# A change to a kernel

A Trainium2 kernel in raw Bass. Each change is traced through the code before it is run; then its result is given, and at the end why.

## The inputs

From the reference program:

~~~python
D_MODEL = 1024
BATCH = 1
SEQ = 512
DEPTH = 2
GRID_W = 64
CTX_LEN = 256
GDN_DK = 128
GDN_DV = 128
GDN_W = D_MODEL // 2
GDN_HEADS = GDN_W // GDN_DV
FNET_W = D_MODEL // 4
FNET_GROUPS = 4
FNET_GDIM = FNET_W // FNET_GROUPS
CONV_W = D_MODEL // 4
CONV_GROUPS = 4
MIX_W = GDN_W + FNET_W + CONV_W
SHORT_CONV = 3
CONV_K = 31
CHUNK = 64
QKV_OFF = 0
Z_OFF = 3 * GDN_W
A_OFF = Z_OFF + GDN_W
B_OFF = A_OFF + 2 * GDN_HEADS
F_OFF = B_OFF + 2 * GDN_HEADS
C_OFF = F_OFF + FNET_W
IN_W = C_OFF + 2 * CONV_W
PEER_HEADS = 8
PEER_NKEYS = 128
PEER_EXPERTS = PEER_NKEYS * PEER_NKEYS
PEER_TOPK = 16
PEER_DQ = 256
PEER_DH = PEER_DQ // 2
PEER_BLOCK = 128
EPS = 1e-6
NEG = -1e30
kernel_name = "hybrid_gdn_fnet_conformer_peer_dit"
_drawn_inputs = setup_inputs
def setup_inputs(seed: int = 0) -> dict:
    key = jax.random.key(seed)
    ks = jax.random.split(key, 24)
    D = D_MODEL
    nrm = lambda k, shape, s: jax.random.normal(k, shape, jnp.float32) * s
    dt = jnp.exp(jax.random.uniform(ks[11], (DEPTH, 2, GDN_HEADS), jnp.float32,
                                    math.log(1e-3), math.log(1e-1)))
    return {
        "x": nrm(ks[0], (BATCH, SEQ, D), 1.0),
        "c": nrm(ks[1], (BATCH, D), 1.0),
        "ctx": nrm(ks[2], (BATCH, CTX_LEN, D), 1.0),
        "c_ctx": nrm(ks[3], (D,), 1.0),
        "w_mod": nrm(ks[4], (DEPTH, D, 6 * D), 0.5 * D ** -0.5),
        "b_mod": nrm(ks[5], (DEPTH, 6 * D), 0.01),
        "norm1": 1.0 + nrm(ks[6], (DEPTH, D), 0.02),
        "norm2": 1.0 + nrm(ks[7], (DEPTH, D), 0.02),
        "w_in": nrm(ks[8], (DEPTH, D, IN_W), D ** -0.5),
        "conv_qkv": nrm(ks[9], (DEPTH, SHORT_CONV, 3 * GDN_W), SHORT_CONV ** -0.5),
        "a_log": jnp.log(jax.random.uniform(ks[10], (DEPTH, 2, GDN_HEADS), jnp.float32, 1.0, 16.0)),
        "dt_bias": dt + jnp.log(-jnp.expm1(-dt)),
        "gdn_norm": 1.0 + nrm(ks[12], (DEPTH, GDN_DV), 0.02),
        "dw_w": nrm(ks[13], (DEPTH, CONV_K, CONV_W), CONV_K ** -0.5),
        "dw_b": nrm(ks[14], (DEPTH, CONV_W), 0.02),
        "gn_w": 1.0 + nrm(ks[15], (DEPTH, CONV_W), 0.02),
        "gn_b": nrm(ks[16], (DEPTH, CONV_W), 0.02),
        "w_out": nrm(ks[17], (DEPTH, MIX_W, D), MIX_W ** -0.5),
        "peer_wq": nrm(ks[18], (DEPTH, D, PEER_HEADS * PEER_DQ), D ** -0.5),
        "peer_keys": nrm(ks[19], (DEPTH, PEER_HEADS, 2, PEER_NKEYS, PEER_DH), PEER_DH ** -0.5),
        "peer_u": nrm(ks[20], (DEPTH, PEER_EXPERTS, D), D ** -0.5),
        "peer_v": nrm(ks[21], (DEPTH, PEER_EXPERTS, D), 1.0),
        "final_norm": 1.0 + nrm(ks[22], (D,), 0.02),
    }
def setup_inputs(seed=0):
    import zlib
    import numpy as np
    out = dict(_drawn_inputs(seed))
    spreads = {}
    factors = {'c_ctx': 2.688,
     'gdn_norm': 3.255,
     'dw_b': 2.849,
     'gn_w': 3.179,
     'gn_b': 3.343,
     'final_norm': 2.821}
    for name, (base, spread) in spreads.items():
        noise = np.random.default_rng([zlib.crc32(name.encode()), seed]).standard_normal(out[name].shape)
        drawn = base * np.exp(spread * noise) if base else spread * noise
        out[name] = __import__('jax').numpy.asarray(drawn.astype(out[name].dtype))
    for name, factor in factors.items():
        out[name] = (out[name] * factor).astype(out[name].dtype)
    return out
~~~

## The kernel

This version passes the check below. Parts that the changes do not touch are left out, as marked.

~~~python
import concourse.bass as bass
from concourse import mybir
from contextlib import ExitStack, contextmanager
FP32 = mybir.dt.float32
U32 = mybir.dt.uint32
ALU = mybir.AluOpType
ACT = mybir.ActivationFunctionType
AXX = mybir.AxisListType.X
P = 128
D = 1024
KD = D // P
SEQ, CTX = 512, 256
T = SEQ + CTX
NT = T // P
NC = CTX // P
DEPTH = 2
GRID_W = 64
H = 4
GW = H * P
CHUNK = 64
IN_W = 4 * GW + 4 * H + 256 + 512
Z_OFF, A_OFF = 3 * GW, 4 * GW
F_OFF = A_OFF + 4 * H
C_OFF = F_OFF + 256
NQKV = 3 * GW // P
TAPS, CONV_K = 3, 31
HALO = CONV_K // 2
PH, NKEYS, TOPK = 8, 128, 16
HP = 2 * PH
SLOTS = PH * TOPK
EPS = 1e-6
LEVELS = [1, 2, 4, 8, 16, 32]
# ... lines 33 to 42 left out
class Kit:
    def c(self, name):
        at = CONSTS.index(name) * P
        return self.cst[:, at:at + P]
    def packed(self, name):
        at = PACKED_AT + PACKED.index(name) * 2 * CHUNK
        return self.cst[:, at:at + 2 * CHUNK].rearrange("p (d n) -> p d n", d=2)
    def c2(self, name):
        at = CONSTS.index(name) * P
        return self.cst[:, at:at + 2 * P]
# ... lines 53 to 61 left out
def phase(nc, kit, *names, gathers=0, in_flight=False):
    with ExitStack() as st:
        kit.phases += 1
        sems = [st.enter_context(nc.semaphore(f"{n}_{kit.phases}")) for n in names]
# ... lines 66 to 76 left out
    def link(ins):
        count[0] += 1
        ins.then_inc(sem, 1)
        eng.wait_ge(sem, count[0])
# ... lines 81 to 88 left out
    at = r * MOD_COLS + j * MOD_N
    return kit.b_mod[L:L + 1, at:at + MOD_N]
def mod_store(kit, L, r, j):
    at = r * MOD_COLS + j * MOD_N
# ... lines 93 to 95 left out
        last = nc.tensor.matmul(kit.ps[32 * j:32 * j + 2, bank, :], kit.condT[:, k, :],
                                piece[:, j * MOD_N:(j + 1) * MOD_N], start=k == 0, stop=k == KD - 1)
    return last
ND = 6 * D // P
DOT_RING = 4
# ... lines 101 to 104 left out
def begin(nc, kit, hT, spare, ahead):
    COND = 32
    with ExitStack() as mem, phase(nc, kit, "const_in", "prm_in", "cond_in", "cols_in", "cond_blank", "cond_silu", "cond_ready",
# ... lines 108 to 112 left out
        x_in, w_in = ins[:NT], ins[NT:]
        sb = lambda name, shape: mem.enter_context(nc.sbuf_tensor(f"begin{name}", shape, FP32))
# ... lines 115 to 123 left out
        ps = kit.ps
# ... lines 125 to 226 left out
HELD_RING = 6
HELD_DIAGS = 3
HELD_A_CHUNK = 6
HELD_A_ROW = 5
# ... lines 231 to 234 left out
        self.nc, self.kit = nc, kit
# ... lines 236 to 269 left out
    def dve(self, dve, n):
        for g in range(self.dots, self.dots + n):
            row = self.rows[g % HELD_RING][:, 0:D]
            dve.wait_ge(self.e_in[g % HELD_RING], 16 * (g // HELD_RING + 1))
            self.nc.vector.tensor_tensor_reduce(out=row, in0=row, in1=self.h, scale=1.0, scalar=0.0, op0=ALU.mult,
                                                op1=ALU.add, accum_out=self.act_v[:, g:g + 1]).then_inc(self.dotted, 1)
            if g >= 2:
                self.add(dve, g - 2)
        self.dots += n
# ... lines 279 to 326 left out
def projection(nc, kit, L, first, hT, qkvT, zs, ab, fT, acc, w, w_in):
    NCV, NFN = 4, 2
    chunks = projection_chunks()
    whole = lambda c: first == 0 or NCV + H <= c < NCV + NQKV
    segments = lambda c: ((0, CTX), (CTX, T)) if whole(NCV + c) else ((CTX, T),)
    ROWS = SEQ // GRID_W
    W = GRID_W + 2 * HALO
    RING = PJ_RING
    NF = len(chunks)
    NU = 2 * H
    with ExitStack() as mem, phase(nc, kit, "mod_in", "mod_prod", "mod_rows", "mod_bias_in", "mod_stored", "wz_in", "proj_ready", "proj_read", "p_ready",
# ... lines 338 to 344 left out
        sb = lambda n, s: mem.enter_context(nc.sbuf_tensor(f"pj{n}_{L}", s, FP32))
# ... lines 346 to 352 left out
        at = KD * ZA
# ... lines 354 to 357 left out
        aT = kit.arena[:, at + 4 * T:at + 6 * T].rearrange("p (c n) -> p c n", c=2)
        gT = kit.arena[:, at + 6 * T:at + 8 * T].rearrange("p (c n) -> p c n", c=2)
# ... lines 360 to 365 left out
        lat = sb("lat", [P, 2, ROWS, W])
        ctx = sb("ctx", [P, 2, CTX + 2 * HALO])
        ps = kit.ps
        with nc.Block() as block:
# ... lines 370 to 466 left out
            def _(act):
                def evacuate(c, out, func):
                    act.wait_ge(proj_ready, c + 1)
                    b = 2 * (c % 2)
                    if whole(c):
                        nc.scalar.activation(out[:, 0:CTX], ps[:, b + 1, 0:CTX], func)
                    nc.scalar.activation(out[:, CTX:T], ps[:, b, 0:SEQ], func).then_inc(proj_read, 1)
                def silu(c):
                    act.wait_ge(y_ready, c + 1)
                    cols = slice(segments(c)[0][0], T)
                    nc.scalar.activation(qkvT[:, c, cols], yT[:, c % 2, cols], ACT.Silu).then_inc(y_used, 1)
# ... lines 478 to 508 left out
                for t in range(NT):
                    act.wait_ge(proj_ready, NF + t + 1)
# ... lines 511 to 515 left out
                    if t == NT - 2:
                        act.wait_ge(dots_turned, 1)
                        nc.scalar.activation(next_rows[0:len(DOTS), :], ps[0:len(DOTS), 1, 0:P], ACT.Copy).then_inc(dots_copied, 1)
            @block.vector
            def _(dve):
                link = linker(dve, dve_step)
                def dots(a, b):
                    for n in range(a, b):
                        m, s = DOTS[n]
                        part = dot_rows[:, n % DOT_RING, :]
# ... lines 526 to 529 left out
                def pad(c):
                    dve.wait_ge(padded, 2)
                    dve.wait_ge(proj_read, NCV)
                    link(nc.vector.tensor_tensor(lat[:, c, :, HALO:HALO + GRID_W],
                                                 aT[:, c, CTX:T].rearrange("p (r w) -> p r w", w=GRID_W),
                                                 gT[:, c, CTX:T].rearrange("p (r w) -> p r w", w=GRID_W), ALU.mult))
                    if first == 0:
                        link(nc.vector.tensor_tensor(ctx[:, c, HALO:HALO + CTX], aT[:, c, 0:CTX], gT[:, c, 0:CTX],
                                                     ALU.mult))
# ... lines 539 to 553 left out
                for c in range(NQKV):
                    tap = lambda j: kit.prm[:, PRM["conv"] + j * NQKV + c:PRM["conv"] + j * NQKV + c + 1]
                    p, y = pT[:, c % 2, :], yT[:, c % 2, :]
                    dve.wait_ge(proj_read, NCV + c + 1)
# ... lines 558 to 570 left out
                    if c == KD - 1:
                        dve.wait_ge(mod_bias_in, 32 * MOD_GROUPS)
                        dve.wait_ge(mod_prod, KD)
                        for j in range(MOD_GROUPS):
                            part = row[32 * j:32 * j + 2, :]
                            nc.vector.tensor_tensor(part, part, ps[32 * j:32 * j + 2, 6, :], ALU.add).then_inc(mod_rows, 1)
                    for n in range(c * TAPS_EACH, min((c + 1) * TAPS_EACH, 2 * CONV_K)):
                        if n % CONV_K == 0:
                            pad(n // CONV_K)
                        tap_rows(n // CONV_K, n % CONV_K)
                    dots(DOTS_FIRST + DOTS_EACH * c, DOTS_FIRST + DOTS_EACH * (c + 1))
                dots(DOTS_FIRST + DOTS_EACH * NQKV, len(DOTS))
# ... lines 583 to 585 left out
                dve.wait_ge(root_turned, 1)
                nc.vector.reciprocal(kit.gw[:, 0, 0:NT * NU], ps[:, 0, 0:NT * NU])
            @block.gpsimd
            def _(pool):
                if first:
                    nc.gpsimd.memset(qkvT[:, 0:H, 0:CTX], 0.0).then_inc(blank, 1)
                nc.gpsimd.memset(lat[:], 0.0).then_inc(padded, 1)
# ... lines 593 to 596 left out
                nc.gpsimd.memset(pick[:, 0, NU - 1:NU], float(P)).then_inc(padded, 1)
                nc.gpsimd.memset(pick[:, 1, NU - 1:NU], 1.0).then_inc(padded, 1)
# ... lines 599 to 618 stand in the diff
        lat = kit.arena[:, PL_FREE + 2 * D:PL_FREE + 2 * D + 2 * ROWS * W].rearrange("p (c r w) -> p c r w", c=2, r=ROWS)
        ZA = GW + 4 * H
        ZH = ZA // 2
        two = lambda at: kit.arena[:, at:at + 2 * SEQ].rearrange("p (c n) -> p c n", c=2)
# ... lines 623 to 628 stand in the diff
        row_eps = kit.arena[:, at + NU * P + 4 * NU:at + NU * P + 4 * NU + 1]
        ps = kit.ps
        with nc.Block() as block:
            @block.sync
            def _(sp):
                for t in range(NL):
                    sp.dma_start(hT[:, :, t * P:(t + 1) * P], h_d[t].rearrange("p (k n) -> p k n", k=KD)
                                 ).then_inc(h_in, 16)
                for c, off in enumerate(chunks):
                    if c == RING:
                        sp.wait_ge(held.row_saved, 16)
# ... lines 640 to 646 stand in the diff
                pe.wait_ge(h_in, 16 * NL)
                for c in range(NF):
                    pe.wait_ge(w_in[c % RING], 16 * (c // RING + 1))
                    if c >= 2:
                        pe.wait_ge(proj_read, c - 1)
                    b = 2 * (c % 2)
                    for k in range(KD):
                        last = nc.tensor.matmul(ps[:, b, :], w[:, c % RING, k, :], hT[:, k, :],
                                                start=k == 0, stop=k == KD - 1)
                        if k == KD - 1:
# ... lines 657 to 662 stand in the diff
                            pe.wait_ge(padded, 6)
                        pe.wait_ge(sq_ready, q + 1)
                        one = pick[:, int(q >= H), NU - 1 - q:2 * NU - 1 - q]
# ... lines 666 to 671 stand in the diff
                    if t >= 2:
                        pe.wait_ge(rows_ready, t - 1)
                    for k in range(KD):
# ... lines 675 to 681 left out
                        if k in (1, 2, 4, 5, 7):
                            held.pe(pe, 1)
                    if t == 1:
                        pe.wait_ge(proj_read, NF)
                        for i in range(NL):
                            last = nc.tensor.matmul(ps[:, 0, i * NU:(i + 1) * NU], root[0:NU, i * P:(i + 1) * P],
                                                    kit.c("ident")[0:NU, 0:NU], start=True, stop=True)
                        last.then_inc(root_turned, 1)
            @block.scalar
            def _(act):
                def evacuate(c, out, func):
                    act.wait_ge(proj_ready, c + 1)
                    nc.scalar.activation(out, ps[:, 2 * (c % 2), :], func).then_inc(proj_read, 1)
                def silu(c):
                    act.wait_ge(y_ready, c + 1)
                    nc.scalar.activation(qkvT[:, c, CTX:T], yT[:, c % 2, :], ACT.Silu).then_inc(y_used, 1)
                def square(c):
                    act.wait_ge(y_used, c + 1)
                    if c >= 2:
                        act.wait_ge(sum_ready, c - 1)
# ... lines 702 to 716 stand in the diff
                    if 0 <= n < NU:
                        square(n)
                act.wait_ge(sum_ready, NU)
                act.wait_ge(padded, 6)
                nc.scalar.activation(root[0:NU, :], ps[0:NU, 4, :], ACT.Sqrt, bias=row_eps[0:NU, :]
# ... lines 722 to 727 stand in the diff
                    nc.scalar.activation(ab[:, NC + t, :], ps[:, 7 - 2 * (t % 2), GW - ZH:ZH], ACT.Copy
                                         ).then_inc(rows_ready, 1)
            @block.vector
# ... lines 731 to 739 stand in the diff
                    out, src = acc[:, c, :].rearrange("p (r w) -> p r w", w=GRID_W), lat[:, c, :, j:j + GRID_W]
                    if j == 0:
                        link(nc.vector.tensor_scalar(out, src, tap, bias, ALU.mult, ALU.add))
                    else:
# ... lines 744 to 763 stand in the diff
                    held.dve(dve, 1)
                    link(nc.vector.scalar_tensor_tensor(out=y[:, 1:SEQ], in0=p[:, 0:SEQ - 1], scalar=tap(0),
                                                        in1=y[:, 1:SEQ], op0=ALU.mult, op1=ALU.add))
                    nc.vector.scalar_tensor_tensor(out=y[:, 0:SEQ - 1], in0=p[:, 1:SEQ], scalar=tap(2),
                                                   in1=y[:, 0:SEQ - 1], op0=ALU.mult, op1=ALU.add
                                                   ).then_inc(y_ready, 1)
                    for i, m in enumerate(range(n * TAPS_EACH, (n + 1) * TAPS_EACH)):
                        if i in (0, 2, 3, 5):
# ... lines 772 to 778 stand in the diff
            @block.gpsimd
            def _(pool):
                nc.gpsimd.memset(lat, 0.0).then_inc(padded, 1)
# ... lines 782 to 787 left out
                held.gathers(pool, SLOTS)
                held.all_landed(pool)
PL_FT = KD * (GW + 4 * H) + 8 * SEQ
PL_SPREAD = PL_FT + 4 * SEQ
PL_FREE = PL_SPREAD + 2 * H * P + 64
def gates(nc, dve, link, v, ab, gate, alog, dt, arg_ready, exp_ready, e_alog, rows_in):
    G = 2 * H
    wide = lambda a: a[:, None, :].to_broadcast([P, ab.shape[1], G])
    dve.wait_ge(rows_in, 32)
    link(nc.vector.tensor_tensor(v[:, 0], ab[:, :, 0:G], wide(dt[:]), ALU.add))
    link(nc.vector.tensor_scalar(v[:, 3], v[:, 0], -1.0, None, ALU.mult))
    nc.vector.tensor_tensor(v[:, 1], v[:, 0], v[:, 3], ALU.max).then_inc(arg_ready, 1)
    dve.wait_ge(exp_ready, 2)
# ... lines 801 to 808 left out
    link(nc.vector.scalar_tensor_tensor(out=v[:, 7], in0=v[:, 7], scalar=2.0, in1=v[:, 5],
                                        op0=ALU.mult, op1=ALU.mult))
    link(nc.vector.scalar_tensor_tensor(out=v[:, 7], in0=v[:, 0], scalar=0.0, in1=v[:, 7],
                                        op0=ALU.max, op1=ALU.add))
    dve.wait_ge(e_alog, 1)
    nc.vector.scalar_tensor_tensor(out=gate[:, :, 0:G], in0=v[:, 7], scalar=-1.0, in1=wide(alog[:]),
                                   op0=ALU.mult, op1=ALU.mult)
def branches_beside_context(nc, kit, L, fT, acc, mixT, qkvT, ab, gate, yacc):
    NU = H
    NK = 2 * H
# ... lines 819 to 837 stand in the diff
        wa = kit.arena[:, at:at + 5 * KD * P].rearrange("p (c k n) -> p c k n", c=5, k=KD)
        wb = sb("wb", [P, 3, KD, P])
        w = lambda c: wa[:, c] if c < 5 else wb[:, c - 5]
# ... lines 841 to 847 stand in the diff
        pT, yT = sb("p", [P, 2, CTX]), sb("y", [P, 2, CTX])
        at += 5 * KD * P
        sq = kit.arena[:, at:at + 2 * CTX].rearrange("p (c n) -> p c n", c=2)
        at += 2 * CTX
        v = kit.arena[:, at:at + 8 * NL * G].rearrange("p (a t g) -> p a t g", a=8, t=NL)
# ... lines 853 to 856 left out
        ps = kit.ps
        ident = kit.c("ident")
        two = lambda a: a.rearrange("p (b n) -> p b n", b=2)
        with nc.Block() as block:
            @block.sync
# ... lines 862 to 870 stand in the diff
                sp.dma_start(alog[:], kit.a_log[L:L + 1].rearrange("l d h -> l (d h)").broadcast_to([P, G])
                             ).then_inc(alog_in, 16)
# ... lines 873 to 889 stand in the diff
                        pe.wait_ge(hT_ready, t)
                    for k in range(KD):
                        last = nc.tensor.transpose(ps[:, 1 + 2 * (k // 4), (k % 4) * P:(k % 4 + 1) * P],
                                                   hb[:, t, k * P:(k + 1) * P], ident)
                    last.then_inc(turned, 1)
# ... lines 895 to 916 stand in the diff
                    for k in range(KD):
# ... lines 918 to 920 left out
                for c in range(NK):
                    pe.wait_ge(w_in[c], 16)
                    if c >= 2:
                        pe.wait_ge(proj_read, c - 1)
# ... lines 925 to 936 left out
                pe.wait_ge(dev_ready, 2)
# ... lines 938 to 943 left out
            def _(dve):
# ... lines 945 to 952 left out
                dve.wait_ge(gate_in, 16)
                link(nc.vector.tensor_tensor(moved, moved, gate_c, ALU.mult))
                dve.wait_ge(x_in, 16)
                nc.vector.tensor_tensor(xb[:, 1, :], xb[:, 1, :], moved, ALU.add).then_inc(x_ready, 1)
                dve.wait_ge(rows_in, 48)
                link(nc.vector.scalar_tensor_tensor(out=sc, in0=sc, scalar=1.0, in1=gain, op0=ALU.add, op1=ALU.mult))
                dve.wait_ge(x_ready, 1)
                dve.wait_ge(ss_ready, NC)
                nc.vector.tensor_scalar(ss[:, 1, :], ss[:, 0, :], 1.0 / D, EPS, ALU.mult, ALU.add).then_inc(ms_ready, 1)
                dve.wait_ge(root_ready, 1)
# ... lines 963 to 968 left out
                def conv(c):
                    tap = lambda j: kit.prm[:, PRM["conv"] + j * NQKV + H + c:PRM["conv"] + j * NQKV + H + c + 1]
                    p, y = pT[:, c % 2, :], yT[:, c % 2, :]
                    dve.wait_ge(proj_read, c + 1)
# ... lines 973 to 979 left out
                def normed(c):
                    dve.wait_ge(dev_ready, c + 1)
                    link(nc.vector.reciprocal(csq[:, c, :], csq[:, c, :]))
                    nc.vector.tensor_tensor(acc[:, c, :], acc[:, c, :], csq[:, c, :], ALU.mult).then_inc(norm_ready, 1)
                for c in range(NK):
                    conv(c)
                    if c == 1:
                        dve.wait_ge(ab_ready, NC)
                        gates(nc, dve, link, vc, ab[:, 0:NC, :], gate[:, 0:NC, :], alog, dt, arg_ctx, exp_ctx, e_alog,
                              alog_in)
# ... lines 990 to 992 left out
                nc.vector.reciprocal(lengths_of(kit)[:, 0:NC, NU:2 * NU],
# ... lines 994 to 1011 stand in the diff
                act.wait_ge(ss_ready, 1)
                row_square(1)
                for c in range(2):
                    act.wait_ge(var_ready, c + 1)
                    nc.scalar.activation(csq[:, c, :], ps[:, 2 * c, :], ACT.Sqrt, bias=kit.eps[:, 0:1]).then_inc(dev_ready, 1)
                act.wait_ge(ms_ready, 1)
                nc.scalar.activation(ss[:, 2, :], ss[:, 1, :], ACT.Sqrt).then_inc(root_ready, 1)
                act.wait_ge(alog_in, 32)
                nc.scalar.activation(alog[:], alog[:], ACT.Exp).then_inc(e_alog, 1)
                def hT_copy(t):
                    act.wait_ge(turned, t + 1)
                    nc.scalar.activation(hT[:, :, t * P:(t + 1) * P].rearrange("p (b k) n -> p b k n", b=2),
                                         ps[:, 1:4:2, :].rearrange("p b (k n) -> p b k n", n=P), ACT.Copy
                                         ).then_inc(hT_ready, 1)
                hT_copy(0)
                act.wait_ge(arg_ready, 1)
# ... lines 1028 to 1036 stand in the diff
                act.wait_ge(ab_ready, NC)
                nc.scalar.activation(gate[:, 0:NC, G:2 * G], ab[:, 0:NC, G:2 * G], ACT.Sigmoid).then_inc(exp_ctx, 1)
                def silu(c):
                    act.wait_ge(y_ready, c + 1)
                    nc.scalar.activation(qkvT[:, H + c, 0:CTX], yT[:, c % 2, :], ACT.Silu).then_inc(y_used, 1)
# ... lines 1042 to 1046 left out
                for c in range(NK):
# ... lines 1048 to 1050 left out
                    nc.scalar.activation(pT[:, c % 2, :], ps[:, 1 + 2 * (c % 2), 0:CTX], ACT.Copy).then_inc(proj_read, 1)
                    if c == 2:
                        act.wait_ge(arg_ctx, 1)
                        nc.scalar.activation(vc[:, 2], vc[:, 1], ACT.Exp, scale=-1.0).then_inc(exp_ctx, 1)
                    if c >= 1:
                        silu(c - 1)
# ... lines 1057 to 1063 left out
                    if c in (5, 6):
                        act.wait_ge(norm_ready, c - 4)
# ... lines 1066 to 1075 left out
def branches(nc, kit, L, first, fT, acc, mixT, ab, gate):
    G = 2 * H
    RING = KD - 1
# ... lines 1079 to 1082 left out
    with ExitStack() as mem, phase(nc, kit, "rows_in", "e_alog", "arg_ready", "exp_ready", "dft_in", "mean_ready",
# ... lines 1084 to 1090 left out
        sb = lambda n, s: mem.enter_context(nc.sbuf_tensor(f"cf{n}_{L}", s, FP32))
        sq = sb("sq", [P, 2, T - lo])
        dft_l = sb("dftl", [P, 4, 2, SEQ])
        dft_c = sb("dftc", [P, 2, 2, CTX])
        half = sb("half", [P, NT * 4 * P]).rearrange("p (t c s n) -> p t c s n", t=NT, c=2, s=2)
        alog = sb("alog", [P, G])
        dt = sb("dt", [P, G])
        at = RING * MOD_COLS + MOD_N
        v = kit.arena[:, at:at + 8 * (NT - first) * G].rearrange("p (a t g) -> p a t g", a=8, t=NT - first)
        ps = kit.ps
# ... lines 1101 to 1103 left out
        with nc.Block() as block:
            @block.sync
            def _(sp):
                sp.dma_start(alog[:], kit.a_log[L:L + 1].rearrange("l d h -> l (d h)").broadcast_to([P, G])
                             ).then_inc(rows_in, 16)
                sp.dma_start(dt[:], kit.dt_bias[L:L + 1].rearrange("l d h -> l (d h)").broadcast_to([P, G])
                             ).then_inc(rows_in, 16)
                for s in range(2):
                    sp.dma_start(dft_l[:, :, s, :], kit.dft_l[s].rearrange("(t p) n -> p t n", p=P)
                                 ).then_inc(dft_in, 16)
                    sp.dma_start(dft_c[:, :, s, :], kit.dft_c[s].rearrange("(t p) n -> p t n", p=P)
                                 ).then_inc(dft_in, 16)
                if L == 0:
                    sp.wait_ge(dft_in, 64)
# ... lines 1118 to 1130 left out
            def _(dve):
# ... lines 1132 to 1142 left out
                for c in range(2):
                    dve.wait_ge(root_ready, c + 1)
# ... lines 1145 to 1147 left out
                if L == 0:
                    dve.wait_ge(mod_bias_in, 32 * MOD_GROUPS)
                    dve.wait_ge(mod_prod, KD)
                    for j in range(MOD_GROUPS):
                        part = row[32 * j:32 * j + 2, :]
# ... lines 1153 to 1233 left out
def gdn_tiles(nc, kit, L, first, hT, qkvT, gate, kt, us, wT, qkd, decs, dts):
# ... lines 1235 to 1237 left out
    NL = len(LEVELS) - 1
# ... lines 1239 to 1247 left out
        sb = lambda n, s: mem.enter_context(nc.sbuf_tensor(f"gd{n}_{L}", s, FP32))
# ... lines 1249 to 1263 left out
        ps = kit.ps
# ... lines 1265 to 1555 left out
def gdn_scan(nc, kit, L, first, hT, qkvT, kt, us, wT, qkd, decs, dts, o):
# ... lines 1557 to 1563 left out
    with ExitStack() as mem, phase(nc, kit, "zeroed", "v_ready", "s_ready", "vo_ready", "vnew_ready", "os_ready",
# ... lines 1565 to 1567 left out
        sb = lambda n, s: mem.enter_context(nc.sbuf_tensor(f"sc{n}_{L}", s, FP32))
# ... lines 1569 to 1572 left out
        part = sb("part", [P, H, P])
        ps = kit.ps
# ... lines 1575 to 1709 left out
        self.nc, self.kit, self.L, self.before = nc, kit, L, before
# ... lines 1711 to 1715 left out
        self.link = linker(nc.vector, dve_step)
# ... lines 1717 to 1777 left out
        nc, link = self.nc, self.link
# ... lines 1779 to 1785 left out
        link(nc.vector.scalar_tensor_tensor(out=h, in0=x, scalar=self.ss[:, 3:4], in1=self.mod[:, 0, :],
                                            op0=ALU.mult, op1=ALU.mult))
# ... lines 1788 to 1790 left out
        nc, link = self.nc, self.link
# ... lines 1792 to 1814 left out
        nc, link, n = self.nc, self.link, heads.stop - heads.start
# ... lines 1816 to 1825 left out
        nc, link, m = self.nc, self.link, SLOTS // parts
# ... lines 1827 to 1842 left out
    def expert_number(self, j, part=0, parts=1):
# ... lines 1844 to 1851 left out
def mix_out(nc, kit, L, tiles, o, mixT, qkvT, zs, z0, w, rows, e_in):
# ... lines 1853 to 1863 left out
    with ExitStack() as mem, phase(nc, kit, "gates_in", "x0", "x1", "sum_sq", "root_sq", "y_ready",
# ... lines 1865 to 1869 left out
        x_in, stored, w_in, wq_in = [x0, x1], [stored0, stored1], [w_a, w_b], [wq_a, wq_b, wq_c, wq_d]
        sb = lambda n, s, t=FP32: mem.enter_context(nc.sbuf_tensor(f"mo{n}_{L}", s, t))
# ... lines 1872 to 1874 left out
        ps = kit.ps
# ... lines 1876 to 2130 left out
        sb = lambda n, s, t=FP32: mem.enter_context(nc.sbuf_tensor(f"pe{n}_{L}", s, t))
# ... lines 2132 to 2145 left out
        ps = kit.ps
# ... lines 2147 to 2475 left out
RING = 8
AHEAD = 7
def backbone(nc, kit, layers=range(DEPTH)):
    kit.phases = 0
    with ExitStack() as mem:
        sb = lambda n, s, t=FP32: mem.enter_context(nc.sbuf_tensor(n, s, t))
        kit.ps = mem.enter_context(nc.psum_tensor("ps", [P, 8, 512], FP32))
        kit.arena = sb("arena", [P, KD * HP * P])
        kit.wq = kit.arena[:, :].rearrange("p (k n) -> p k n", k=KD)
        kit.cst = sb("cst", [P, IOTA_AT + TOPK])
        kit.iota = kit.cst[:, IOTA_AT:]
        kit.eps = sb("eps", [P, 2])
        kit.prms = sb("prm", [P, DEPTH, NPRM])
        kit.condT = sb("condT", [P, KD, 2])
        kit.hc = sb("hc", [P, 2, D])
        kit.eid = sb("eid", [P, 2, SLOTS], U32)
        kit.gw = sb("gw", [P, 2, SLOTS])
        kit.x_d = nc.dram_tensor("x_rows", [T, D], FP32, kind="Internal").ap()
        kit.mod_d = nc.dram_tensor("mod_rows", [DEPTH, 2, 6 * D], FP32, kind="Internal").ap()
        kit.h_d = nc.dram_tensor("h_turned", [NT - NC, P, KD * P], FP32, kind="Internal").ap()
# ... lines 2496 to 2517 left out
        kit.prm = kit.prms[:, 0, :]
        order = list(range(NC, NT)) + list(range(NC))
        zs = low[:, LOW_Z:LOW_Z + NT * GW].rearrange("p (t n) -> p t n", t=NT)
        with nc.sbuf_tensor("fT", [P, 2, T], FP32) as fT, nc.sbuf_tensor("acc", [P, 2, T], FP32) as acc:
            with nc.sbuf_tensor("pjw", [P, PJ_RING, KD, P], FP32) as w, phase(nc, kit, "w0", "w1", "w2") as w_in:
# ... lines 2523 to 2529 left out
        with nc.sbuf_tensor("wide", [P, 8 * D], FP32) as wide, phase(
                nc, kit, *["e%d" % r for r in range(RING)], *["r%d" % r for r in range(HELD_RING)], *HELD_SEMS,
                gathers=RING + HELD_RING) as sems:
            rows = row_ring(wide)
            held_rows = [kit.arena[:, PL_FREE:PL_FREE + 2 * D]] + rows[0:HELD_RING - 1]
            held = HeldTile(nc, kit, 0, NT - 1, sems[RING:], held_rows)
# ... lines 2536 to 2541 left out
            fT, acc = two(PL_FT), two(PL_FT + 2 * SEQ)
            with nc.sbuf_tensor("parts", [P, (3 + HELD_DIAGS) * SLOTS], FP32) as parts:
# ... lines 2544 to 2547 left out
        with nc.sbuf_tensor("wide_last", [P, 8 * D], FP32) as wide, phase(
# ... lines 2549 to 2577 left out
def laid_out(a):
# ... lines 2579 to 2585 left out
    part = lambda lo, hi: w_in[:, :, :, lo:hi].reshape(DEPTH, P, KD * (hi - lo))
# ... lines 2587 to 2594 left out
    kit = Kit()
    kit.x, kit.ctx, kit.cond_t, kit.prm_t, kit.keys_t = a["x"], a["ctx"], a["cond_t"], a["prm_t"], a["keys_t"]
    kit.w_mod, kit.b_mod, kit.norm1, kit.norm2 = a["w_mod"], a["b_mod"], a["norm1"], a["norm2"]
    kit.w_cols, kit.w_z, kit.w_ab = a["w_cols"], a["w_z"], a["w_ab"]
    kit.a_log, kit.dt_bias = a["a_log"], a["dt_bias"]
    kit.gdn_norm, kit.w_out = a["gdn_norm"], a["w_out"]
    kit.peer_wq, kit.experts = a["peer_wq"], a["experts"]
    kit.begin_cols = a["begin_cols"]
    kit.mod_t, kit.mod_bt, kit.cond_rows = a["mod_t"], a["mod_bt"], a["cond_rows"]
    kit.final_norm, kit.consts, kit.dft_l, kit.dft_c = a["final_norm"], a["consts"], a["dft_l"], a["dft_c"]
    kit.out = out
# ... lines 2606 to 2620 left out
~~~

## The check

Each version is built for the chip and then run in the instruction-level simulator with its race detector on. The run must end, and the outputs must be finite and agree with the reference within bounds. A version can fail by a data race, a semaphore race, a deadlock, NaN or inf, wrong values, a read of memory that it has not written, or a refusal by the build. The simulator fills memory that was never written with NaN and refuses most reads of bytes that still belong to an earlier tile.

## Change 1, to the kernel above

~~~diff
--- before.py
+++ after.py
@@ -599,20 +599,21 @@
                 nc.gpsimd.memset(row_eps[0:H, :], EPS * P).then_inc(padded, 1)
 def projection_latents(nc, kit, L, h_d, hT, qkvT, zs, ab, fT, acc, held):
     NCV, NFN = 4, 2
-    chunks = ([C_OFF + c * P for c in range(NCV)] + [c * P for c in range(NQKV)]
-              + [F_OFF + c * P for c in range(NFN)])
+    chunks = ([C_OFF + c * P for c in range(NCV)] + [F_OFF + c * P for c in range(NFN)]
+              + [c * P for c in range(NQKV)])
     ROWS = SEQ // GRID_W
     W = GRID_W + 2 * HALO
     RING = 3
     NF = len(chunks)
     NU = 2 * H
     NL = NT - NC
-    LAG = NCV + 2
+    LAG = NCV + NFN + 2
+    HALF_AT, SEQ_AT = NCV + 2, NCV + 7
     with ExitStack() as mem, phase(nc, kit, "w0", "w1", "w2", "wz_in", "proj_ready", "proj_read", "y_ready", "y_used",
                                    "rows_ready", "padded", "sq_ready", "sum_ready", "root_ready", "root_turned",
-                                   "dve_step", "h_in") as (
+                                   "dve_step", "h_in", "conv_padded", "dft_in", "half_ready", "half_read", "seq_ready", "seq_read") as (
             w0, w1, w2, wz_in, proj_ready, proj_read, y_ready, y_used, rows_ready, padded, sq_ready, sum_ready,
-            root_ready, root_turned, dve_step, h_in):
+            root_ready, root_turned, dve_step, h_in, conv_padded, dft_in, half_ready, half_read, seq_ready, seq_read):
         w_in = [w0, w1, w2]
         sb = lambda n, s: mem.enter_context(nc.sbuf_tensor(f"pl{n}_{L}", s, FP32))
         w = sb("w", [P, RING, KD, P])
@@ -623,6 +624,11 @@
         wz = kit.arena[:, 0:KD * ZA].rearrange("p (k n) -> p k n", k=KD)
         at = KD * ZA
         aT, gT, pT, yT = (two(at + i * 2 * SEQ) for i in range(4))
+        dft_l = kit.arena[:, 0:NL * 2 * SEQ].rearrange("p (t s n) -> p t s n", t=NL, s=2)
+        in_gates = kit.arena[:, at + 2 * SEQ:at + 4 * SEQ]
+        behind = PL_FREE + 2 * D + 2 * ROWS * W
+        half = [part.rearrange("p (t c s n) -> p t c s n", t=2, c=2, s=2)[:, i]
+                for part in (in_gates, kit.arena[:, behind:behind + 8 * P]) for i in range(2)]
         sq, root = aT, kit.arena[:, at + 2 * SEQ:at + 3 * SEQ]
         at = PL_SPREAD
         pick = kit.arena[:, at + NU * P:at + NU * P + 4 * NU].rearrange("p (s n) -> p s n", s=2)
@@ -640,7 +646,12 @@
                     if c >= RING:
                         sp.wait_ge(proj_ready, c - RING + 1)
                     sp.dma_start(w[:, c % RING, :, :], w_chunk(kit, L, off)).then_inc(w_in[c % RING], 16)
-                    if c == NF // 2:
+                    if c == RING:
+                        for s in range(2):
+                            sp.dma_start(dft_l[:, :, s, :], kit.dft_l[s].rearrange("(t p) n -> p t n", p=P)
+                                         ).then_inc(dft_in, 16)
+                    if c == SEQ_AT + NL + 1:
+                        sp.wait_ge(seq_ready, NFN)
                         sp.dma_start(wz, kit.w_z[L].rearrange("p (k n) -> p k n", k=KD)).then_inc(wz_in, 16)
             @block.tensor
             def _(pe):
@@ -657,6 +668,24 @@
                             last.then_inc(proj_ready, 1)
                         if k not in (1, 4):
                             held.pe(pe, 1)
+                    t = c - HALF_AT
+                    for i in range(2 if 0 <= t < NL else 0):
+                        if t == 0:
+                            pe.wait_ge(proj_read, NCV + i + 1)
+                        else:
+                            pe.wait_ge(half_read, 2 * (t - 1) + i + 1)
+                        nc.tensor.matmul(ps[:, 5 + i, 0:2 * P], fT[:, i, t * P:(t + 1) * P], kit.c2("C64"),
+                                         start=True, stop=True).then_inc(half_ready, 1)
+                    t = c - SEQ_AT
+                    if t == 0:
+                        pe.wait_ge(half_read, 2 * NL)
+                        pe.wait_ge(dft_in, 32)
+                    for i in range(2 if 0 <= t < NL else 0):
+                        for s in range(2):
+                            last = nc.tensor.matmul(ps[:, 6 + i, :], half[t][:, i, s, :], dft_l[:, t, s, :],
+                                                    start=(t, s) == (0, 0), stop=(t, s) == (NL - 1, 1))
+                        if t == NL - 1:
+                            last.then_inc(seq_ready, 1)
                     q = c - LAG - 1
                     if 0 <= q < NU:
                         if q == 0:
@@ -666,6 +695,7 @@
                         nc.tensor.matmul(ps[0:NU, 4, :], one, sq[:, q % 2, :], start=q == 0, stop=q == NU - 1
                                          ).then_inc(sum_ready, 1)
                 pe.wait_ge(wz_in, 16)
+                pe.wait_ge(seq_read, NFN)
                 for t in range(NL):
                     if t == 1:
                         pe.wait_ge(root_ready, 1)
@@ -702,15 +732,26 @@
                     nc.scalar.activation(sq[:, c % 2, :], qkvT[:, c, CTX:T], ACT.Square).then_inc(sq_ready, 1)
                 for c in range(NF):
                     held.act(act, HELD_A_CHUNK)
-                    n = c - NCV
-                    if n < 0:
+                    n = c - NCV - NFN
+                    if c < NCV:
                         evacuate(c, (aT if c < 2 else gT)[:, c % 2, :], ACT.Copy if c < 2 else ACT.Sigmoid)
-                    elif n < NQKV:
+                    elif n < 0:
+                        evacuate(c, fT[:, c - NCV, :], ACT.Copy)
+                    else:
                         if n >= 2:
                             act.wait_ge(y_ready, n - 1)
                         evacuate(c, pT[:, n % 2, :], ACT.Copy)
-                    else:
-                        evacuate(c, fT[:, n - NQKV, :], ACT.Copy)
+                    t = c - HALF_AT - 1
+                    if t == 0:
+                        act.wait_ge(conv_padded, 1)
+                    for i in range(2 if 0 <= t < NL else 0):
+                        act.wait_ge(half_ready, 2 * t + i + 1)
+                        nc.scalar.activation(half[t][:, i].rearrange("p s n -> p (s n)"), ps[:, 5 + i, 0:2 * P], ACT.Copy
+                                             ).then_inc(half_read, 1)
+                    if c == SEQ_AT + NL:
+                        for i in range(NFN):
+                            act.wait_ge(seq_ready, i + 1)
+                            nc.scalar.activation(fT[:, i, :], ps[:, 6 + i, :], ACT.Copy).then_inc(seq_read, 1)
                     n = c - LAG
                     if 0 <= n < NQKV:
                         silu(n)
@@ -722,6 +763,8 @@
                                      ).then_inc(root_ready, 1)
                 for t in range(NL):
                     held.act(act, HELD_A_ROW)
+                    if NF + t - LAG < NQKV:
+                        silu(NF + t - LAG)
                     act.wait_ge(proj_ready, NF + t + 1)
                     nc.scalar.activation(zs[:, t, 0:ZH], ps[:, 6 - 2 * (t % 2), 0:ZH], ACT.Silu)
                     nc.scalar.activation(zs[:, t, ZH:GW], ps[:, 7 - 2 * (t % 2), 0:GW - ZH], ACT.Silu)
@@ -731,9 +774,9 @@
             def _(dve):
                 link = linker(dve, dve_step)
                 def pad(c):
-                    link(nc.vector.tensor_tensor(lat[:, c, :, HALO:HALO + GRID_W],
-                                                 aT[:, c, :].rearrange("p (r w) -> p r w", w=GRID_W),
-                                                 gT[:, c, :].rearrange("p (r w) -> p r w", w=GRID_W), ALU.mult))
+                    return nc.vector.tensor_tensor(lat[:, c, :, HALO:HALO + GRID_W],
+                                                   aT[:, c, :].rearrange("p (r w) -> p r w", w=GRID_W),
+                                                   gT[:, c, :].rearrange("p (r w) -> p r w", w=GRID_W), ALU.mult)
                 def tap_rows(c, j):
                     tap = kit.prm[:, PRM["dw"] + 2 * j + c:PRM["dw"] + 2 * j + c + 1]
                     bias = kit.prm[:, PRM["dwb"] + c:PRM["dwb"] + c + 1]
@@ -744,20 +787,21 @@
                         link(nc.vector.scalar_tensor_tensor(out=out, in0=src, scalar=tap, in1=out,
                                                             op0=ALU.mult, op1=ALU.add))
                 TAPS_EACH = -(-2 * CONV_K // NQKV)
-                for c in range(NF):
+                for c in range(NQKV + LAG):
                     n = c - LAG
                     if n < 0:
                         held.dve(dve, HELD_A_CHUNK)
-                        if n == -1:
+                        if c == NCV + 1:
                             dve.wait_ge(padded, 1)
                             dve.wait_ge(proj_read, NCV)
                             pad(0)
-                            pad(1)
+                            pad(1).then_inc(conv_padded, 1)
+                            dve.wait_ge(conv_padded, 1)
                         continue
                     tap = lambda j: kit.prm[:, PRM["conv"] + j * NQKV + n:PRM["conv"] + j * NQKV + n + 1]
                     p, y = pT[:, n % 2, :], yT[:, n % 2, :]
                     held.dve(dve, 1)
-                    dve.wait_ge(proj_read, NCV + n + 1)
+                    dve.wait_ge(proj_read, NCV + NFN + n + 1)
                     if n >= 2:
                         dve.wait_ge(y_used, n - 1)
                     link(nc.vector.tensor_scalar(y, p, tap(1), None, ALU.mult))
@@ -772,7 +816,7 @@
                             held.dve(dve, 1)
                         if m < 2 * CONV_K:
                             tap_rows(m // CONV_K, m % CONV_K)
-                held.dve(dve, NL * HELD_A_ROW)
+                held.dve(dve, SLOTS - held.dots)
                 held.settle(dve)
                 dve.wait_ge(root_turned, 1)
                 nc.vector.reciprocal(kit.gw[:, 0, NC * NU:NT * NU], ps[:, 0, 0:NL * NU])
@@ -819,19 +863,17 @@
     G = 2 * H
     NL = NT - NC
     with ExitStack() as mem, phase(nc, kit, *["w%d" % c for c in range(NK)], "wab_in", "x_in", "gate_in", "rows_in",
-                                   "alog_in", "dft_in", "e_alog", "arg_ready", "exp_ready", "arg_ctx", "exp_ctx", "x_ready",
+                                   "alog_in", "e_alog", "arg_ready", "exp_ready", "arg_ctx", "exp_ctx", "x_ready",
                                    "ss_ready", "ms_ready", "root_ready", "h_ready", "turned", "hT_ready", "proj_ready",
                                    "proj_read", "ab_done", "ab_ready", "y_ready", "y_used", "padded", "sq_ready",
                                    "sum_ready", "len_ready", "len_turned", "mean_ready", "cent_ready",
-                                   "csq_ready", "var_ready", "dev_ready", "norm_ready", "half_ready", "half_read",
-                                   "seq_ready", "dve_step") as sems:
+                                   "csq_ready", "var_ready", "dev_ready", "norm_ready", "dve_step") as sems:
         w_in = sems[:NK]
-        (wab_in, x_in, gate_in, rows_in, alog_in, dft_in, e_alog, arg_ready, exp_ready, arg_ctx, exp_ctx, x_ready, ss_ready,
+        (wab_in, x_in, gate_in, rows_in, alog_in, e_alog, arg_ready, exp_ready, arg_ctx, exp_ctx, x_ready, ss_ready,
          ms_ready, root_ready, h_ready, turned, hT_ready, proj_ready, proj_read, ab_done, ab_ready, y_ready, y_used, padded,
          sq_ready, sum_ready, len_ready, len_turned, mean_ready, cent_ready, csq_ready, var_ready,
-         dev_ready, norm_ready, half_ready, half_read, seq_ready, dve_step) = sems[NK:]
+         dev_ready, norm_ready, dve_step) = sems[NK:]
         sb = lambda n, s: mem.enter_context(nc.sbuf_tensor(f"ci{n}_{L}", s, FP32))
-        half = kit.arena[:, 0:NL * 4 * P].rearrange("p (t c s n) -> p t c s n", t=NL, c=2, s=2)
         gate_c, gain, sc, sh = (kit.arena[:, (2 + i) * D:(3 + i) * D] for i in range(4))
         xb = kit.arena[:, 6 * D:8 * D].rearrange("p (i n) -> p i n", n=D)
         at = PL_FT + 4 * SEQ
@@ -841,7 +883,6 @@
         hb = kit.hc
         moved = kit.hc[:, 1, :]
         junk = kit.hc[:, 0, :]
-        dft_l = sb("dftl", [P, NL, 2, SEQ])
         csq = sb("csq", [P, 2, SEQ])
         hT = sb("hT", [P, KD, CTX])
         wab = sb("wab", [P, KD, 4 * H])
@@ -862,9 +903,6 @@
             def _(sp):
                 sp.dma_start(gate_c, mod_row(kit, L - 1, 0, 5)).then_inc(gate_in, 16)
                 sp.dma_start(xb, kit.x_d[0:CTX, :].rearrange("(t p) n -> p t n", p=P)).then_inc(x_in, 16)
-                for s in range(2):
-                    sp.dma_start(dft_l[:, :, s, :], kit.dft_l[s].rearrange("(t p) n -> p t n", p=P)
-                                 ).then_inc(dft_in, 16)
                 sp.dma_start(sc, mod_row(kit, L, 0, 1)).then_inc(rows_in, 16)
                 sp.dma_start(gain, kit.norm1[L:L + 1, :].broadcast_to([P, D])).then_inc(rows_in, 16)
                 sp.dma_start(sh, mod_row(kit, L, 0, 0)).then_inc(rows_in, 16)
@@ -873,17 +911,10 @@
                 sp.dma_start(dt[:], kit.dt_bias[L:L + 1].rearrange("l d h -> l (d h)").broadcast_to([P, G])
                              ).then_inc(alog_in, 16)
                 sp.dma_start(wab[:], kit.w_ab[L].rearrange("p (k n) -> p k n", k=KD)).then_inc(wab_in, 16)
-                sp.wait_ge(dft_in, 32)
                 for c in range(NK):
                     sp.dma_start(w(c), w_chunk(kit, L, GW + c * P)).then_inc(w_in[c], 16)
             @block.tensor
             def _(pe):
-                def seq(c):
-                    for i in range(NL):
-                        for s in range(2):
-                            last = nc.tensor.matmul(ps[:, 6 + c, :], half[:, i, c, s, :], dft_l[:, i, s, :],
-                                                    start=(i, s) == (0, 0), stop=(i, s) == (NL - 1, 1))
-                    last.then_inc(seq_ready, 1)
                 def turn(t):
                     pe.wait_ge(h_ready, t + 1)
                     if t:
@@ -895,22 +926,12 @@
                 for c in range(2):
                     nc.tensor.matmul(ps[:, 2 * c, :], kit.c("gmean"), acc[:, c, :], start=True, stop=True
                                      ).then_inc(mean_ready, 1)
-                for n in range(2 * NL):
-                    t, c = divmod(n, 2)
-                    if n >= 2:
-                        pe.wait_ge(half_read, n - 1)
-                    nc.tensor.matmul(ps[:, 4 + n % 2, 0:2 * P], fT[:, c, t * P:(t + 1) * P], kit.c2("C64"),
-                                     start=True, stop=True).then_inc(half_ready, 1)
                 for c in range(2):
                     pe.wait_ge(csq_ready, c + 1)
                     nc.tensor.matmul(ps[:, 2 * c, :], kit.c("gmean"), csq[:, c, :], start=True, stop=True
                                      ).then_inc(var_ready, 1)
-                pe.wait_ge(dft_in, 32)
-                pe.wait_ge(half_read, 2 * NL)
-                seq(0)
                 turn(0)
                 turn(1)
-                seq(1)
                 pe.wait_ge(wab_in, 16)
                 pe.wait_ge(hT_ready, NC)
                 for t in range(NC):
@@ -994,18 +1015,11 @@
                                      ps[:, 0, 0:NC * NU].rearrange("p (t g) -> p t g", g=NU))
             @block.scalar
             def _(act):
-                def half_copy(n):
-                    t, c = divmod(n, 2)
-                    act.wait_ge(half_ready, n + 1)
-                    nc.scalar.activation(half[:, t, c].rearrange("p s n -> p (s n)"), ps[:, 4 + n % 2, 0:2 * P], ACT.Copy
-                                         ).then_inc(half_read, 1)
                 def row_square(t):
                     nc.scalar.activation(junk, xb[:, t, :], ACT.Square, accum_out=ss[:, 0, t:t + 1]).then_inc(ss_ready, 1)
                 for c in range(2):
                     act.wait_ge(cent_ready, c + 1)
                     nc.scalar.activation(csq[:, c, :], acc[:, c, :], ACT.Square).then_inc(csq_ready, 1)
-                for n in range(2 * NL):
-                    half_copy(n)
                 act.wait_ge(x_in, 16)
                 row_square(0)
                 act.wait_ge(x_ready, 1)
@@ -1028,9 +1042,7 @@
                 nc.scalar.activation(v[:, 2], v[:, 1], ACT.Exp, scale=-1.0).then_inc(exp_ready, 1)
                 hT_copy(1)
                 nc.scalar.activation(gate[:, NC:NT, G:2 * G], ab[:, NC:NT, G:2 * G], ACT.Sigmoid).then_inc(exp_ready, 1)
-                for c in range(2):
-                    act.wait_ge(seq_ready, c + 1)
-                    nc.scalar.activation(mixT[:, 4 + c, CTX:T], ps[:, 6 + c, :], ACT.Copy)
+                nc.scalar.activation(mixT[:, 4:6, CTX:T], fT, ACT.Copy)
                 for t in range(NC):
                     act.wait_ge(ab_done, t + 1)
                     nc.scalar.activation(ab[:, t, :], ps[:, 4 + t, 0:4 * H], ACT.Copy).then_inc(ab_ready, 1)
~~~

### Trace

1. Hunks in order.
- `projection_latents` head: F chunks move ahead of QKV, `LAG` goes 6 to 8, `HALF_AT`=6, `SEQ_AT`=11, six semaphores added.
- Views: `dft_l`, `in_gates`, `half` in the arena.
- SP: two DFT loads at c==3, `wz` load moved to c==16 behind `seq_ready`.
- PE: half products in banks 5 and 6, sequence products in banks 6 and 7, a wait on `seq_read`.
- ACT: evacuation order, half copies, `fT` overwritten, two late `silu` calls.
- DVE: `pad` unlinked, loop of 20, tail `SLOTS - held.dots`.
- `branches_beside_context`: the whole DFT removed, with semaphores `dft_in`, `half_*`, `seq_ready`; one copy `fT` to `mixT[:, 4:6, CTX:T]`.

2. Arena columns. ZA=528, so `at`=4224; aT 4224-5248, gT 5248-6272, pT 6272-7296, yT 7296-8320. PL_FT=8320 (fT to 9344, acc to 10368), PL_SPREAD=10368, PL_FREE=11456. lat is 13504 plus 2*8*94=1504, ending at 15008. `behind`=15008, ending at 16032; the arena has 8*16*128=16384. `dft_l` is 0-4096, inside the wz range 0-4224. `in_gates` is exactly gT. 1024 columns are 2*2*2*128, so every rearrange fits. Bounds close.

3. Does `dft_l` meet `wz`? SP at c==16 does `sp.wait_ge(seq_ready, NFN)`, and PE increments after the last accumulation of i=0 and i=1 at c=14. Matmuls complete in program order by the Trainium skill's TensorE page, so value 2 covers every DFT read. PE needs no chunk past 14 to get there, and chunk 16 is issued before the wait. No cycle. The two DFT loads share `dft_in`, but PE waits for the full 32. This closes.

4. Half products. PE c=6..9 gives t=0..3. At t=0 it waits `proj_read` 5 then 6: chunks 4 and 5, now fT. Next trips wait `half_read` 1,2 / 3,4 / 5,6, covering the copy out of bank 5+i. ACT c=7..10 waits `half_ready` 2t+i+1, that is 1 to 8. At c=11 PE waits `half_read` 8 before bank 6 restarts as a sequence bank. `start` is true once per bank at (0,0), with banks 6 and 7 distinct, so neither group clears the other. The DVE and ACT never touch those banks at that time in printed lines; the banks that `held.pe` uses are left out.

5. Does half[0] overwrite gT before `pad` reads it? ACT waits `conv_padded` 1 at t=0. `pad(0)` itself carries no increment; only `pad(1)` does. The VectorE page warns that a dependent read needs a semaphore. The queue is strict FIFO, so `pad(1)` completing covers `pad(0)`. The dependent reads of lat do get one: `dve.wait_ge(conv_padded, 1)`. The pads write different c, so they have no mutual hazard. aT, reused as `sq`, is first written at ACT c=8, after that wait. Closed.

6. root sits on half[0] columns. It is written after `sum_ready` 8, which PE gives at c=16, past the t=0 sequence product at c=11. Closed.

7. Convolution indices. QKV n is chunk n+6. DVE waits `NCV + NFN + n + 1`=n+7 evacuations, the right chunk. ACT evacuates n into `pT[:, n % 2]` after `y_ready` n-1, so n-2 is finished. silu(n) at c=n+8 covers n=0..9; row trips t=0,1 give `NF + t - LAG`=10, 11. DVE's `range(20)` gives n=0..11, and n=11 waits `y_used` 10, set by silu(9) at c=17. Squares n=0..7 fall at c=8..15, and PE's q=c-9 at c=9..16, inside NF=18. All counts meet.

8. Held counts. ACT: 18*6+4*5=128. PE: the same. DVE: 8*6=48, then per n 1+1+4=6 for 12 trips gives 120; the tail is 128-120=8. The old sum 36+72+20=128 shows `held.dots` starts at 0. Closed.

9. Can the held ring lock with the new waits? At PE c=7 the final wait `half_read` 1 needs ACT c=7. ACT there needs dots through g=47; DVE needs rows reused from g=41, released in PE c=6. PE's own held.pe for g=47 needs what ACT does for that slot in `held.act`, the first thing at c=7. DVE before g=49 also needs `proj_read` 7, which ACT gives at c=6. No cycle is seen.

At c=9, ACT wants `y_ready` 2, which follows g=54 and 55; of their rows 48 and 49, the first belongs to PE c=8, the second to DVE's own `add` 49, done with g=51. Closed on printed lines.

10. The tail. ACT t=0 does g=108..112, then silu(10) wants `y_ready` 11 from DVE trip 18, after g=108, 109. Fine. PE t=0 uses g=108..112; `add` 112 comes with g=114, the first call of DVE trip 19. Silu(10) and row 0's `proj_ready` let ACT start t=1, without that add. Then g=115 adds 113, supplied by ACT t=1, and `y_ready` 12 follows. Later taps g=116..119 reuse rows 110..113; 113 is released by DVE's own `add` 113, done with g=115. silu(11) therefore completes. The bodies of `held.act` and `held.pe` are left out, so this assumes waits per slot.

11. Row banks. t=0 uses 6 and 7: `pe.wait_ge(seq_read, NFN)` protects them, ACT having copied at c==15. t=1 uses 4 and 5: `root_ready` covers 4, and `half_read` 8 covers 5. The overwritten fT was last read by half products, complete before `seq_ready`. Closed.

12. `branches_beside_context`. fT at 8320-9344 must survive until the copy. gate_c to sh occupy 2048-6144, xb 6144-8192, and wa starts at `PL_FT + 4 * SEQ`=10368. None touch it. The copy is [P,2,512] SBUF to SBUF on ACT, legal. Its former waits on `seq_ready` guarded only the PSUM source; `hT_copy(1)` before it already waits `turned` 2. The removed `sp.wait_ge(dft_in, 32)` had no remaining reader. `mean`, `var` and `turn` banks 0,2 and 1,3 keep their own waits. No leftover use of a removed semaphore stands in the printed code.

13. Values: same `C64` product, same accumulation over (t, s), now staged through fT; the arithmetic is unchanged. Six extra semaphores join one phase while another loses six from its list; space shrinks with the `ci` `dftl` buffer gone.

14. Forecast: no fault is met. The riskiest access is half[0] over gT, closed by `act.wait_ge(conv_padded, 1)`; next is wz over `dft_l`, closed by `sp.wait_ge(seq_ready, NFN)`. Residual doubt lies in unprinted held banks and arena users past 15008. The version should pass.

Verdict before the run: it passes the check (chance of passing: 83 in 100).

### Result

The version passed the check. It also gave the right result on a Trainium2 chip.

## Why change 1 passed

A near version deadlocked:

~~~text
DeadlockException: Deadlock detected!
simulate(): machine quiescent with 46 timeline(s) still parked — deadlock:
  core 0 I-21925: parked on SemWait { wait: SyncWait { sync_type: semaphore, id: 251, ant_name: Some("diag_ready_7"), wait_mode: sem_ge_imm, wait_value: Some(63), wait_reg: None }, receive_overhead_ns: 29 }
  core 0 I-22744: parked on SemWait { wait: SyncWait { sync_type: semaphore, id: 175, ant_name: Some("y_ready_10"), wait_mode: sem_ge_imm, wait_value: Some(12), wait_reg: None }, receive_overhead_ns: 8 }
[cut]
~~~

From that version to this one:

~~~diff
--- before.py
+++ after.py
@@ -763,7 +763,7 @@
                                      ).then_inc(root_ready, 1)
                 for t in range(NL):
+                    held.act(act, HELD_A_ROW)
                     if NF + t - LAG < NQKV:
                         silu(NF + t - LAG)
-                    held.act(act, HELD_A_ROW)
                     act.wait_ge(proj_ready, NF + t + 1)
                     nc.scalar.activation(zs[:, t, 0:ZH], ps[:, 6 - 2 * (t % 2), 0:ZH], ACT.Silu)
~~~

The delicate place is the row loop on ACT. With `LAG` at 8, the chunk loop ends at `silu(9)`, so `silu(10)` and `silu(11)` run at t=0 and t=1.

After 18 chunks and the first row, ACT has done held dots 0 to 112. DVE's last trip begins at g=114. Its first `held.dve(dve, 1)` adds 112, its second takes g=115 and adds 113, and only then comes `.then_inc(y_ready, 1)` for the twelfth time. Held dot 113 is the first in ACT's `held.act(act, HELD_A_ROW)` at t=1. That call stands before `silu(NF + t - LAG)`, so ACT supplies 113 before it waits for `y_ready` 12.

The near version has the two swapped. Its ACT waits in `silu(11)` for `y_ready` 12 while DVE, on its way to that increment, needs held work that ACT has yet to issue. The message shows `y_ready_10` parked at 12, which is that wait. The other printed wait, `diag_ready_7` at 63, is likely on the held dots' side; the bodies that would name its engine and dot are left out, and the list is cut.

The rule comes from the code and the message: an engine that waits must already have issued what the other engine needs to reach the increment.

The trace in hindsight. The forecast was right. Step 10 decided it: g=112 with the first call of the last trip, 113 with the second, `y_ready` 12 after it, ACT's held work first. It rested on the left-out bodies of `held.act` and `held.pe`, as it says; the near version's deadlock supports that reading.

Step 9 is false in "the final wait `half_read` 1": at PE c=7 the waits are 1 and then 2, both given by ACT c=7, so its conclusion stands. Step 13 is false in "another loses six from its list": four go, `dft_in`, `half_ready`, `half_read` and `seq_ready`.

The doubts about held banks and arena users past 15008 are settled for this version: it passed the check and was right on the chip.

To carry over. When a longer lag moves work past the end of a loop on an in-order engine, check that each moved wait stands after the work the signalling engine needs first, tracing the last trips with real counts.
